# Transformer block: pooling, differential and cross attention, 32-expert mixture

A Trainium2 kernel in Tile, and a series of changes to it. Each change is traced through the code, then its result is given.

`dense` keeps the tokens in `x_sb` and runs pooling, differential attention and cross attention, splitting fp32 operands into F32R `hi` and `lo` parts that `mm3` multiplies in three products. `experts` then loops over `e` from 0 to 32: iteration `e` forms the gate and up products of expert `e`, `down` finishes expert `e - 1`, and `dispatch` prepares expert `e + 2`. Two experts share one set of `sums` tiles, which `combine` multiplies by one-hot matrices into a PSUM `pair` and adds to `x_sb`. Weights stream through 17 `slot` tiles, PSUM holds four `bank` and two `pair` slots, and most tags of pool `mw` have a single slot. Tile orders engines by tracked dependences; in the expert phase `in_order` is on, so `queued` also places each PE instruction that `mm`, `tr` or `when` issues behind the PE instruction written before it.

## The inputs

The reference program's inputs, by name, type and shape:

~~~text
x: float32 [1, 512, 1024]
positions: int32 [1, 512]
mem: float32 [1, 256, 1024]
attn_norm_g: float32 [1, 1024]
w_in: float32 [1, 1024, 2048]
w_pool: float32 [1, 4, 128, 128]
pool_scale: float32 [1, 512]
lambda_q1: float32 [1, 64]
lambda_k1: float32 [1, 64]
lambda_q2: float32 [1, 64]
lambda_k2: float32 [1, 64]
subln_g: float32 [1, 128]
w_out: float32 [1, 1024, 1024]
xattn_norm_g: float32 [1, 1024]
mem_norm_g: float32 [1, 1024]
w_cq: float32 [1, 1024, 1024]
w_ckv: float32 [1, 1024, 2048]
w_co: float32 [1, 1024, 1024]
ffn_norm_g: float32 [1, 1024]
w_router: float32 [1, 1024, 32]
b_router: float32 [1, 32]
w_gu: float32 [1, 32, 1024, 2048]
b_gu: float32 [1, 32, 2048]
w_down: float32 [1, 32, 1024, 1024]
b_down: float32 [1, 32, 1024]
final_norm_g: float32 [1024]
~~~

## The kernel

This version passes the check below. Parts that the changes do not touch are left out, as marked.

~~~python
import math
from contextlib import contextmanager, nullcontext
import numpy as np
import concourse.bass as bass
import concourse.tile as tile
from concourse import mybir
F32 = mybir.dt.float32
F32R = mybir.dt.float32r
BF = mybir.dt.bfloat16
I32 = mybir.dt.int32
U32 = mybir.dt.uint32
AF = mybir.ActivationFunctionType
OP = mybir.AluOpType
AX = mybir.AxisListType
PSUM = bass.MemoryType.PSUM
DRAM = bass.MemoryType.DRAM
P = 128
D = 1024
S = 512
NT = S // P
KT = D // P
MEM = 256
NE = 32
EPS = 1e-5
CAP = 96
MORE = (S - 1) // CAP
ALPHA = 1.702
LIMIT = 7.0
LAM_INIT = 0.8 - 0.6 * math.exp(0.0)
POOL_WINDOWS = (2, 4, 8, 16)
INV_FREQ = [float(np.float32(f)) for f in (
    1.0, 0.19392274, 0.03760603, 0.0072926646, 0.0014142136, 0.0002742482,
    5.3182957e-05, 1.0313385e-05)]
def two_pi_parts():
    rest, parts = 2 * math.pi, []
    for bits in (9, 20, 31):
        q = math.floor(rest * 2 ** bits) / 2 ** bits
        parts.append(q)
        rest -= q
    parts.append(float(np.float32(rest)))
    return parts
class Halves:
    def __init__(self, hi, lo):
        self.hi, self.lo = hi, lo
    def k(self, k):
        return self.hi[k // 4][:, k % 4], self.lo[k // 4][:, k % 4]
class Block:
    def __init__(self, tc, ins, out):
        self.tc, self.nc, self.out = tc, tc.nc, out
        self.todo, self.pe_last, self.in_order, self.pinned = [], {}, False, False
        for k, v in ins.items():
            setattr(self, k, v)
    def later(self, n, fn):
        self.todo.append([n, fn])
    def step(self):
        for t in self.todo:
            t[0] -= 1
        due = [t for t in self.todo if t[0] <= 0]
        self.todo = [t for t in self.todo if t[0] > 0]
        for t in due:
            t[1]()
    def flush(self):
        while self.todo:
            self.todo.pop(0)[1]()
    @contextmanager
    def queued(self):
        if not self.in_order:
            yield
            return
        bb = self.nc.cur_bb
        with self.tc.issue_after(self.pe_last[id(bb)][1]) if id(bb) in self.pe_last else nullcontext():
            yield
        self.pe_last[id(bb)] = bb, next(i for i in reversed(bb.bb.instructions)
                                        if i.engine == mybir.EngineType.PE)
    @contextmanager
    def when(self, flag):
        with self.queued(), self.tc.If(flag):
            yield
    def mm(self, *a, **k):
        with self.queued():
            self.pin(self.nc.tensor.matmul(*a, **k))
    def tr(self, *a):
        with self.queued():
            self.pin(self.nc.tensor.transpose(*a))
    def split(self, hi, lo, src, scale=None):
        nc = self.nc
        if scale is None:
            self.pin(nc.scalar.activation(hi, src, AF.Copy))
            self.pin(nc.vector.tensor_tensor(lo, src, hi.bitcast(F32), op=OP.subtract))
        else:
            nc.scalar.activation(hi, src, AF.Copy, scale=scale)
            nc.vector.scalar_tensor_tensor(lo, src, scale, hi.bitcast(F32), op0=OP.mult,
                                           op1=OP.subtract)
    def mm3(self, ps, lhs, rhs, start, stop):
        (lh, ll), (rh, rl) = lhs, rhs
        mm = self.mm
        mm(ps, lh, rh, start=start, stop=False, skip_group_check=True)
        mm(ps, lh, rl, start=False, stop=False, skip_group_check=True)
        mm(ps, ll, rh, start=False, stop=stop, skip_group_check=True)
    def warm(self, n):
        t = self.bank("warm")
        for _ in range(n):
            self.mm(t[:, :P], self.ones, self.ones, start=True, stop=True)
    def bank(self, name, shape=(P, 512)):
        return self.ps1.tile(list(shape), F32, name=name, tag="bank")
    def pair(self, name, shape=(P, 2, 512)):
        return self.ps2.tile(list(shape), F32, name=name, tag="pair")
    def slot(self, name, shape, dt=F32):
        return self.big.tile(list(shape), dt, name=name, tag="slot")
    def halves(self, name, n=512):
        return Halves(*([self.slot(name + c, [P, 4, n], F32R) for _ in range(2)] for c in "hl"))
    def weights(self, order):
        self.w_order, self.w_raw, self.w_ready = order, [], []
    def w_load(self, cuts=1):
        if self.w_order:
            w, c0, a = self.w_order.pop(0)
            t = self.slot("w", [P, 4, 512])
            v = w[512 * a:512 * a + 512, c0:c0 + 512].rearrange("(k p) n -> p k n", p=P)
            for k in range(0, 4, 4 // cuts):
                self.nc.sync.dma_start(t[:, k:k + 4 // cuts], v[:, k:k + 4 // cuts])
            self.w_raw.append(t)
    def w_split(self):
        if not self.w_raw:
            self.w_load()
        if self.w_raw:
            t = self.w_raw.pop(0)
            hi, lo = self.slot("w_hi", [P, 4, 512], F32R), self.slot("w_lo", [P, 4, 512], F32R)
            for b in range(2):
                c = slice(2 * b, 2 * b + 2)
                self.split(hi[:, c], lo[:, c], t[:, c])
            self.w_ready.append((hi, lo))
    def w_next(self, ahead=1):
        while len(self.w_ready) < 1:
            self.w_split()
        r = self.w_ready.pop(0)
        while len(self.w_ready) < ahead and (self.w_raw or self.w_order):
            self.w_split()
        self.w_load()
        return r
    def pin(self, ins):
        if self.pinned:
            self.tc.keep_in_program_order(ins)
    def rstd(self, ss, n, name, out=None):
        nc = self.nc
        shape = list(ss.shape)
        v, y, t = (self.sm.tile(shape, F32, name=name + c) for c in "vyt")
        nc.vector.tensor_scalar(v, ss, 1.0 / n, EPS, op0=OP.mult, op1=OP.add)
# ... lines 148 to 150 left out
        for k in range(3):
            nc.vector.tensor_tensor(t, y, y, op=OP.mult)
            nc.vector.scalar_tensor_tensor(t, t, -0.5, v, op0=OP.mult, op1=OP.mult)
            o = y if out is None or k < 2 else out
            nc.vector.scalar_tensor_tensor(o, t, 1.5, y, op0=OP.add, op1=OP.mult)
        return o
    def turn(self, x, g, dst, i, a):
        nc = self.nc
        c = slice(i * P, (i + 1) * P)
        pt = self.bank("hT", (P, 4, P))
        for b in range(4):
            self.tr(pt[:, b], x[:, b * P:(b + 1) * P], self.ident)
        t = self.wk.tile([P, 4, P], F32, name="hg", tag="a")
        self.pin(nc.vector.tensor_tensor(t, pt, g[:, 4 * a:4 * a + 4, None].to_broadcast([P, 4, P]), op=OP.mult))
        self.split(dst.hi[a][:, :, c], dst.lo[a][:, :, c], t)
    def squares(self, x, ss):
        t = self.wk.tile([P, D], F32, name="sq", tag="row")
        self.pin(self.nc.scalar.activation(t[:, :x.shape[1]], x, AF.Square, accum_out=ss))
    def gain(self, v, name):
        t = self.dn.tile([P, KT], F32, name=name)
        self.pin(self.nc.sync.dma_start(t, v.rearrange("(k p) -> p k", p=P)))
        return t
    def constants(self):
        nc = self.nc
        c = self.cst
        self.ones = c.tile([P, P], BF, name="ones")
        nc.vector.memset(self.ones, 1.0)
        self.jp = self.dn.tile([P, P], I32, name="jp")
        nc.gpsimd.iota(self.jp, pattern=[[1, P]], base=0, channel_multiplier=-1)
        self.ident = c.tile([P, P], F32, name="ident")
        nc.vector.tensor_scalar(self.ident, self.jp, 0.0, None, op0=OP.is_equal)
    def rotary_tables(self, r):
        nc, sm = self.nc, self.sm
        one = lambda name, shape: sm.tile(shape, F32, name=name, bufs=1)
        pi = sm.tile([NT, P], I32, name="pos_i", tag="odd")
        nc.sync.dma_start(pi, self.positions.rearrange("o (i p) -> (o i) p", p=P))
        pf = sm.tile([NT, P], F32, name="pos_f", tag="odd")
# ... lines 188 to 193 left out
        MAGIC = 1.5 * 2.0 ** 23
# ... lines 195 to 208 left out
        self.cs = self.dn.tile([P, 2, 2, NT, 8], F32, name="cos_sin")
# ... lines 210 to 213 left out
    def rotary(self, dst, src, i, r=None):
# ... lines 215 to 218 left out
        t = self.sm.tile([P, 4, 8, 8], F32, name="rot", bufs=1)
# ... lines 220 to 226 left out
    def accumulators(self, name):
        a = [self.pair(name) for _ in range(2)]
        return [a[i % 2][:, i // 2] for i in range(4)]
# ... lines 230 to 243 left out
    def features_by_piece(self, act, evac, name):
        acc = self.accumulators(name)
        for a in range(2):
            hi, lo = self.w_next()
            for f in range(4):
                c = slice(f * P, (f + 1) * P)
                for b in range(4):
                    self.mm3(acc[f], (hi[:, b, c], lo[:, b, c]), act.k(4 * a + b), a + b == 0, a == 1 and b == 3)
                if a:
                    evac(f, acc[f])
                self.step()
# ... lines 255 to 283 left out
    def dense(self):
# ... lines 285 to 287 left out
        x = self.x_sb = self.cst.tile([P, NT, D], F32, name="x")
        xv = self.x[0].rearrange("(i p) d -> p i d", p=P)
        load_x = lambda i, a: self.pin(nc.sync.dma_start(x[:, i, 512 * a:512 * a + 512],
                                                         xv[:, i, 512 * a:512 * a + 512]))
        self.pinned = True
# ... lines 293 to 307 left out
        ss = self.dn.tile([P, 4, NT], F32, name="sums")
        def turn(n):
            a, i = n // NT, n % NT
            self.turn(x[:, i, 512 * a:512 * a + 512], g1, h, i, a)
        def before(a, i):
# ... lines 313 to 318 left out
            if n == 1:
                self.w_split()
            if n == 3:
                self.rstd(ss[:, 0], D, "rstd", rs[:, 0])
                nc.vector.tensor_scalar(rs[:, 1], rs[:, 0], 0.125, None, op0=OP.mult)
            if n == 5:
                self.pinned = False
        self.warm(24)
        turn(0)
        self.w_split()
        turn(1)
        self.warm(24)
        rs = self.dn.tile([P, 3, NT], F32, name="scales")
        v = self.dn.tile([P, NT, 512], F32, name="v")
        self.tokens_by_piece(h, lambda i, ps: nc.scalar.activation(v[:, i], ps, AF.Copy, scale=rs[:, 0, i:i + 1]),
                             "vps", before, 0)
        m = self.slot("mem_sb", [P, 2, D])
# ... lines 336 to 340 left out
        gm = self.gain(self.mem_norm_g[0], "g_mem")
        mh = Halves(*([t[:, 0:4], t[:, 4:8]] for t in (self.slot("m" + c, [P, KT, MEM], F32R) for c in "hl")))
        for i in range(2):
            t = self.wk.tile([P, D], F32, name="row")
            nc.scalar.activation(t, m[:, i], AF.Copy, scale=rm[:, i:i + 1])
            for a in range(2):
                self.later(2 + i, lambda t=t, i=i, a=a: self.turn(t[:, 512 * a:512 * a + 512], gm, mh, i, a))
        cols = self.columns()
        u = self.slot("u", [P, 4, S])
        rb = self.wk.tile([P, S], F32, name="r_bcast", tag="a")
        one = self.wk.tile([P, P], F32, name="one", tag="a")
        nc.gpsimd.memset(one, 1.0)
        pr = self.bank("r_bcast")
        for i in range(NT):
            t = self.wk.tile([P, P], F32, name="r_diag", tag="turned")
            nc.vector.tensor_scalar(t, ident, rs[:, 0, i:i + 1], None, op0=OP.mult)
            self.mm(pr[:, i * P:(i + 1) * P], one, t, start=True, stop=True)
        nc.scalar.activation(rb, pr, AF.Copy)
        self.features_by_piece(h, lambda f, ps: nc.vector.tensor_tensor(u[:, f], ps, rb, op=OP.mult), "pps")
# ... lines 360 to 364 left out
        def turned(dst, r=None):
            def evac(i, ps):
                t = self.wk.tile([P, 512], F32, name="turned")
                self.rotary(t, ps, i, r)
                def rest():
                    pt = self.bank("qkT", (P, 4, P))
                    for c in range(4):
                        self.tr(pt[:, c], t[:, c * P:(c + 1) * P], ident)
                    o = slice(i * P, (i + 1) * P)
                    self.split(dst[0][:, :, o], dst[1][:, :, o], pt)
                self.later(1, rest)
            return evac
# ... lines 377 to 382 left out
        def start(a, i):
            if (a, i) == (1, 3):
                next(attention)
        self.tokens_by_piece(h, turned(kT, rs[:, 0]), "kps", start)
        next(fill)
        for _ in attention:
            pass
        ck, cv = self.ck, self.cv
        for _ in fill:
            self.step()
        self.flush()
        h2 = Halves([], [])
        def add(c):
            def evac(i, ps):
                xi = x[:, i, 512 * c:512 * c + 512]
                nc.vector.tensor_tensor(xi, ps, xi, op=OP.add)
                self.squares(xi, ss[:, 2 + c, i:i + 1])
                self.later(1, lambda: self.turn(xi, g2, h2, i, c))
            return evac
        for c in range(2):
            for l, n in ((h2.hi, "h2h"), (h2.lo, "h2l")):
                l.append(self.slot(n, [P, 4, S], F32R))
            self.tokens_by_piece(y, add(c), "ops")
# ... lines 406 to 412 left out
        for j in range(2):
            self.features_by_piece(h2, lambda f, ps: self.split(cq.hi[j][:, f], cq.lo[j][:, f], ps), "cqps")
        ckT = [self.slot("ckT" + c, [P, KT, MEM], F32R) for c in "hl"]
        cvs = [self.slot("cvs" + c, [P, 2, D], F32R) for c in "hl"]
        for n in range(2):
            c = slice(4 * n, 4 * n + 4)
            self.split(ckT[0][:, c], ckT[1][:, c], ck[:, c])
        for n in range(2):
            self.split(cvs[0][:, n], cvs[1][:, n], cv[:, n])
        self.flush()
        co = self.cross_attention(cq, ckT, cvs, rs[:, 2])
        self.router_start()
        self.load_gate_up(0)
        for c in range(2):
            def add(i, ps):
                xi = x[:, i, 512 * c:512 * c + 512]
                nc.vector.tensor_tensor(xi, ps, xi, op=OP.add)
                self.logits(i, c)
                if c:
                    nc.scalar.dma_start(self.rows[i * P:(i + 1) * P, :D], x[:, i])
# ... lines 433 to 436 left out
    def columns(self):
        nc = self.nc
        r = self.sm.tile([5, P], F32, name="rows", tag="odd")
        nc.sync.dma_start(r[0:4], self.pool_scale[0].rearrange("(g p) -> g p", p=P))
        nc.sync.dma_start(r[4:5], self.subln_g)
        pt = self.bank("colT")
        self.tr(pt[:, :5], r, self.ident[:5, :5])
        c = self.cols = self.dn.tile([P, 5], F32, name="cols")
        nc.vector.tensor_copy(c[:, 0:4], pt[:, 0:4])
        nc.vector.tensor_scalar(c[:, 4:5], pt[:, 4:5], 1.0 - LAM_INIT, None, op0=OP.mult)
        return c
    def lambdas(self):
        nc = self.nc
        l = self.wk.tile([P, 4, 64], F32, name="lams", tag="turned")
        for i, v in enumerate((self.lambda_q1, self.lambda_k1, self.lambda_q2, self.lambda_k2)):
            nc.sync.dma_start(l[:, i], v[0].partition_broadcast(P))
        lv = l.rearrange("p (a b) f -> p a b f", b=2)
        t = lv[:, :, 0]
        nc.vector.tensor_tensor(t, t, lv[:, :, 1], op=OP.mult)
        e = self.sm.tile([P, 2], F32, name="lame")
        nc.vector.tensor_reduce(e, t, axis=AX.X, op=OP.add)
        nc.scalar.activation(e, e, AF.Exp)
        self.lam = self.dn.tile([P, 1], F32, name="lam")
        nc.vector.tensor_tensor(self.lam, e[:, 0:1], e[:, 1:2], op=OP.subtract)
        nc.vector.tensor_scalar(self.lam, self.lam, LAM_INIT, None, op0=OP.add)
    def pooling(self, u, cols, y):
        nc = self.nc
        y.hi[0], y.lo[0] = self.slot("y_h", [P, 4, S], F32R), self.slot("y_l", [P, 4, S], F32R)
        wp = self.wk.tile([P, 4, P], F32, name="w_pool", tag="turned")
        nc.sync.dma_start(wp, self.w_pool[0].rearrange("g c d -> c g d"))
        wps = self.dn.tile([P, 2, 4, P], F32R, name="wp_s")
        self.split(wps[:, 0], wps[:, 1], wp)
        ti = self.sm.tile([P, 16], F32, name="ti", bufs=1)
# ... lines 470 to 473 left out
        for g, w in enumerate(POOL_WINDOWS):
            a = ug = u[:, g]
            for h in (1, 2, 4, 8)[:g + 1]:
                b = self.wk.tile([P, S], F32, name="win", tag="turned")
# ... lines 478 to 480 left out
            mt = self.wk.tile([P, S], F32, name="mixed", tag="a")
# ... lines 482 to 485 left out
            mx = self.wk.tile([P, 2, S], F32R, name="mx", tag="pr")
            self.split(mx[:, 0], mx[:, 1], mt)
            def rest(g=g, mx=mx):
                ps = self.bank("yp")
                self.mm3(ps, (wps[:, 0, g], wps[:, 1, g]), (mx[:, 0], mx[:, 1]), True, True)
                self.split(y.hi[0][:, g], y.lo[0][:, g], ps, scale=cols[:, g:g + 1])
            self.later((2, 4, 5, 7)[g], rest)
    def to_ck(self, j):
        return lambda f, ps: self.nc.scalar.activation(self.ck[:, 4 * j + f:4 * j + f + 2], ps, AF.Copy)
    def to_cv(self, j):
        return lambda i, ps: self.nc.scalar.activation(self.cv[:, i, 512 * j:512 * j + 512], ps, AF.Copy)
    def fillers(self, mh):
        for j in range(2):
            yield from self.memory_keys(mh, self.to_ck(j))
        self.cv = self.slot("cv", [P, 2, D])
        yield from self.memory_values(mh, self.to_cv(0))
    def diff_attention(self, qT, kT, v, y, scale, fill):
        nc = self.nc
        o_ps = {}
        def scores(qb, h):
# ... lines 506 to 517 left out
            mx = self.sm.tile([P, 2], F32, name="mx")
            pr = self.wk.tile([P, 2, 512], F32, name="pr")
            sums = self.sm.tile([P, 2], F32, name="sums")
# ... lines 521 to 534 left out
        def turn(qb, h, pr):
            at = self.bank("aT", (P, 4, P))
            for b in range(qb + 1):
                self.tr(at[:, b], pr[:, 0, b * P:(b + 1) * P], self.ident)
            a = self.wk.tile([P, 4, P], F32, name="a")
            nc.scalar.activation(a[:, :qb + 1], at[:, :qb + 1], AF.Copy)
            self.later(1, lambda: weigh(qb, h, a))
        def weigh(qb, h, a):
# ... lines 543 to 548 left out
            if h == (0, 3)[qb > 0]:
                o = o_ps.pop(qb)
                sq = self.wk.tile([P, 4, P], F32, name="sq", tag="turned")
                nc.scalar.activation(sq, o, AF.Square)
                ss = self.sm.tile([P, 4], F32, name="oss")
                nc.vector.tensor_reduce(ss, sq, axis=AX.X, op=OP.add)
                r = self.rstd(ss, P, "orstd")
                on = self.wk.tile([P, 4, P], F32, name="on", tag="turned")
                nc.vector.tensor_tensor(on, o, r[:, :, None].to_broadcast([P, 4, P]), op=OP.mult)
                self.later(2, lambda: out(qb, on))
        def out(qb, on):
            pt = self.bank("oT", (P, 4, P))
            for h in range(4):
                self.tr(pt[:, h], on[:, h], self.ident)
            q = slice(qb * P, (qb + 1) * P)
            self.split(y.hi[1][:, :, q], y.lo[1][:, :, q], pt, scale=self.cols[:, 4:5])
# ... lines 565 to 575 left out
    def cross_attention(self, cq, ckT, cv, scale):
# ... lines 577 to 579 left out
        def scores(i):
            t = slice(i * P, (i + 1) * P)
            pr = self.wk.tile([P, 4, MEM], F32, name="cp", tag="row")
            sums = self.sm.tile([P, 4], F32, name="csum")
            mx = self.sm.tile([P, 4], F32, name="cmx")
# ... lines 585 to 604 left out
        def turn(i, pr):
            t = slice(i * P, (i + 1) * P)
            for a in range(2):
                pt = self.bank("pT", (P, 4, P))
                for b in range(4):
                    self.tr(pt[:, b], pr[:, 2 * a + b // 2, (b % 2) * P:(b % 2) * P + P], self.ident)
                self.split(pT.hi[a][:, :, t], pT.lo[a][:, :, t], pt)
# ... lines 612 to 637 left out
    def moe_constants(self):
        nc, c, jp = self.nc, self.cst, self.jp
        self.before = c.tile([P, P], BF, name="before")
        nc.vector.tensor_scalar(self.before, jp, 0.0, None, op0=OP.is_gt)
        self.iota1 = c.tile([P, 2 * P], BF, name="iota1")
# ... lines 643 to 646 left out
        self.iota_e = c.tile([P, NE], F32, name="iota_e")
        nc.gpsimd.iota(self.iota_e, pattern=[[1, NE]], base=0, channel_multiplier=0,
                       allow_small_or_imprecise_dtypes=True)
        self.tv = c.tile([P, NT, NE, 6], BF, name="tv")
        pc = self.sm.tile([P, 1], F32, name="pc", bufs=1)
# ... lines 652 to 657 left out
        self.iota_t = c.tile([P, S], F32, name="iota_t")
        nc.gpsimd.iota(self.iota_t, pattern=[[1, S]], base=0, channel_multiplier=0,
                       allow_small_or_imprecise_dtypes=True)
        self.iota_s = c.tile([P, CAP], F32, name="iota_s")
        nc.gpsimd.iota(self.iota_s, pattern=[[1, CAP]], base=1, channel_multiplier=0,
                       allow_small_or_imprecise_dtypes=True)
        self.bits = c.tile([1, 2, 16], F32, name="bits")
# ... lines 665 to 672 left out
        self.bias = c.tile([P, D], F32R, name="bias")
# ... lines 674 to 676 left out
        m = self.sm.tile([P, 64], I32, name="pick_i", bufs=1)
        nc.vector.tensor_scalar(m, jp[:, 0:64], 63, None, op0=OP.bitwise_and)
        self.pick = c.tile([P, 3, 2, 2, NE], F32R, name="pick")
# ... lines 680 to 683 left out
    def router_start(self):
        nc, c = self.nc, self.cst
        self.g3 = c.tile([P, KT], F32, name="g_ffn")
        nc.sync.dma_start(self.g3, self.ffn_norm_g[0].rearrange("(p j) -> p j", p=P))
        gk = self.gain(self.ffn_norm_g[0], "g_ffn_k")
        wr = self.wk.tile([P, KT, NE], F32, name="w_router", tag="turned")
        nc.sync.dma_start(wr, self.w_router[0].rearrange("(k p) e -> p k e", p=P))
        self.wr = self.dn.tile([P, KT, NE], F32, name="w_router_g")
        nc.gpsimd.tensor_tensor(self.wr, wr, gk[:, :, None].to_broadcast([P, KT, NE]), op=OP.mult)
        self.pl = self.bank("logit", (P, NT, P))
        self.ss = c.tile([P, 2, NT], F32, name="x_ss")
        self.br = self.dn.tile([P, NE], F32, name="b_router")
        nc.sync.dma_start(self.br, self.b_router[0].partition_broadcast(P))
        self.rows = self.dr.tile([S, D + 8], F32, name="x_rows")
    def logits(self, i, c):
# ... lines 699 to 701 left out
        def turn():
            pt = self.bank("h3T", (P, 4, P))
            for b in range(4):
                self.tr(pt[:, b], x[:, b * P:(b + 1) * P], self.ident)
            hT = self.wk.tile([P, 4, P], F32, name="h3T", tag="turned")
            nc.scalar.activation(hT, pt, AF.Copy)
            self.later(1, lambda: multiply(hT))
        def multiply(hT):
            for b in range(4):
                self.mm(self.pl[:, i, :NE], hT[:, b], self.wr[:, 4 * c + b], start=i + c + b == 0,
                        stop=c == 1 and b == 3, skip_group_check=True)
        self.later(2, turn)
    def route(self):
        nc, x, c = self.nc, self.x_sb, self.cst
        ss = self.sm.tile([P, NT], F32, name="ss_x")
        nc.vector.tensor_tensor(ss, self.ss[:, 0], self.ss[:, 1], op=OP.add)
        self.rs = c.tile([P, NT], F32, name="rs")
        self.rstd(ss, D, "rstd_x", self.rs)
        t = self.wk.tile([P, D], F32, name="route", tag="row")
        r8 = c.tile([P, NT, 8], F32, name="rs8")
        nc.scalar.activation(r8, self.rs[:, :, None].to_broadcast([P, NT, 8]), AF.Copy)
        nc.scalar.dma_start(self.rows[:, D:].rearrange("(i p) o -> p i o", p=P), r8)
        lg = self.gate = c.tile([P, NT, NE], F32, name="gate")
        nc.vector.tensor_tensor(lg, self.pl[:, :, :NE], self.rs[:, :, None].to_broadcast([P, NT, NE]), op=OP.mult)
        nc.vector.tensor_tensor(lg, lg, self.br[:, None, :].to_broadcast([P, NT, NE]), op=OP.add)
        self.top = c.tile([P, NT, 8], F32, name="top")
# ... lines 728 to 736 left out
        sel = self.sel = c.tile([P, NT, NE], BF, name="sel")
# ... lines 738 to 748 left out
        self.slot_no = c.tile([P, NT, NE], F32, name="slot_no")
        nc.vector.scalar_tensor_tensor(self.slot_no, pp[:, :, :NE], 1.0, sel, op0=OP.add, op1=OP.mult)
    def gates(self):
        nc, g = self.nc, self.gate
        all_e = lambda t: t.to_broadcast([P, NT, NE])
        self.tc.keep_in_program_order(
            nc.vector.tensor_tensor(g, g, all_e(self.top[:, :, 0:1]), op=OP.subtract))
        nc.scalar.activation(g, g, AF.Exp)
        nc.vector.tensor_tensor(g, g, self.sel, op=OP.mult)
        den = self.ms.tile([P, NT, 1], F32, name="top_d", bufs=1)
        nc.vector.tensor_reduce(den[:, :, 0], g, axis=AX.X, op=OP.add)
        nc.vector.reciprocal(den, den)
        nc.vector.tensor_tensor(g, g, all_e(den), op=OP.mult)
        rest = self.ms.tile([P, NT, NE], F32, name="gate_r", bufs=1)
        tv = self.tv
        nc.vector.tensor_copy(tv[:, :, :, 2], self.gate)
        nc.vector.tensor_tensor(rest, self.gate, tv[:, :, :, 2], op=OP.subtract)
        nc.vector.tensor_copy(tv[:, :, :, 3], rest)
        nc.vector.tensor_tensor(tv[:, :, :, 4], rest, tv[:, :, :, 3], op=OP.subtract)
    def count(self):
# ... lines 769 to 772 left out
        f = self.ms.tile([1, 2, 16], F32, name="flags")
        nc.vector.scalar_tensor_tensor(f, pc[0:1, :NE].rearrange("p (a k) -> p a k", a=2), 64.5, self.bits,
                                       op0=OP.is_gt, op1=OP.mult)
        w = self.ms.tile([1, 2], F32, name="flag_w")
        nc.vector.tensor_reduce(w, f, axis=AX.X, op=OP.add)
        self.words = self.cst.tile([1, 2], I32, name="words")
        nc.vector.tensor_copy(self.words, w)
        self.word = [nc.tensor.value_load(self.words[0:1, k:k + 1]) for k in range(2)]
        self.left = self.cst.tile([P, MORE, NE], F32, name="left")
        for b in range(MORE):
            nc.vector.tensor_scalar(self.left[:, b], pc[:, :NE], CAP * (b + 1) + 0.5, None, op0=OP.is_gt)
        n = self.ms.tile([1, 1], F32, name="more_f")
        nc.vector.tensor_reduce(n, self.left[0:1].rearrange("p b e -> p (b e)"), axis=AX.X, op=OP.add)
        self.more = self.cst.tile([1, 1], I32, name="more")
        nc.vector.tensor_copy(self.more, n)
    def flag(self, e):
        return (self.word[e // 16] & (1 << (e % 16))) > 0
    def load_down_biases(self):
        raw = [self.mw.tile([P, 512], F32, name="b_down_raw", tag=t, bufs=1) for t in ("g512", "s512")]
        v = self.b_down[0].rearrange("e (h n) -> h e n", h=2)
        for k in range(3):
            for h in range(2):
                self.nc.scalar.dma_start(raw[h][32 * k:32 * k + 32], v[h])
        return raw
    def round_down_biases(self, raw):
        nc, keep = self.nc, self.tc.keep_in_program_order
        bd = [self.mw.tile([P, 512], F32R, name="b_down", tag=t, bufs=1)[:96] for t in ("aT4", "ohc")]
        for b, r in zip(bd, raw):
            keep(nc.scalar.activation(b, r[:96], AF.Copy))
            keep(nc.vector.tensor_tensor(b[32:64], r[32:64], b[32:64].bitcast(F32), op=OP.subtract))
        return bd
    def down_biases(self, bd):
        nc, mw = self.nc, self.mw
        pt = self.bank("gT")
        for i in range(NT):
            self.tr(pt[:NE, i * P:(i + 1) * P], self.gate[:, i], self.ident)
        gt = mw.tile([96, S], F32R, name="gT", tag="oh", bufs=1)
        nc.scalar.activation(gt[0:32], pt[:NE], AF.Copy)
        nc.vector.tensor_copy(gt[32:64], gt[0:32].bitcast(F32))
        nc.vector.tensor_tensor(gt[64:96], pt[:NE], gt[0:32].bitcast(F32), op=OP.subtract)
        return bd, gt
    def one_hots(self, pt, slot_no, tv):
        nc = self.nc
        oh = self.mw.tile([P, NT, 2 * P], BF, name="oh", bufs=1)
        for i in range(NT):
            nc.vector.tensor_scalar(oh[:, i], self.iota1, slot_no[:, i], None, op0=OP.is_equal)
        for l in range(2):
            for i in range(NT):
                self.mm(pt[:, l], oh[:, i, l * P:(l + 1) * P], tv[:, i], start=i == 0, stop=i == NT - 1)
    def slots(self, pt, n):
        nc = self.nc
        t = self.ms.tile([P, n, 2, 6], F32, name="slots")
        nc.vector.tensor_copy(t, pt)
        tok = self.ms.tile([P, n, 2], F32, name="tok", bufs=5)
        nc.vector.scalar_tensor_tensor(tok, t[:, :, :, 1], float(P), t[:, :, :, 0], op0=OP.mult, op1=OP.add)
        gat = self.ms.tile([P, n, 2], F32, name="gat", bufs=5)
        nc.vector.tensor_tensor(gat, t[:, :, :, 2], t[:, :, :, 3], op=OP.add)
        nc.vector.tensor_tensor(gat, gat, t[:, :, :, 4], op=OP.add)
        gi = self.ms.tile([CAP, n], I32, name="gi", bufs=5)
# ... lines 832 to 835 left out
    def dispatch(self, e0, n):
        pt = self.bank("slots", (P, n, 2, 6))
        for e in range(e0, e0 + n):
            self.one_hots(pt[:, e - e0], self.slot_no[:, :, e:e + 1], self.tv[:, :, e])
        return self.slots(pt, n)
    def gather(self, gi, name="xg"):
        nc = self.nc
        xg = self.mw.tile([CAP, D + 8], F32, name="xg", bufs=1)
        nc.gpsimd.indirect_dma_start(out=xg, out_offset=None, in_=self.rows,
                                     in_offset=bass.IndirectOffsetOnAxis(ap=gi, axis=0))
        return xg
    def normed(self, xg):
        self.tc.keep_in_program_order(
            self.nc.scalar.activation(xg[:, :D], xg[:, :D], AF.Copy, scale=xg[:, D:D + 1]))
        return xg[:, :D].rearrange("s (q j) -> s j q", j=KT)
    def to_features(self, xg):
        nc = self.nc
        xT = self.mw.tile([P, KT, CAP], F32, name="xT", bufs=1)
        pt = self.pair("xgT", (P, KT, P))
        for j in range(KT):
            self.tr(pt[:, j, :CAP], xg[:, j], self.ident[:CAP, :CAP])
        for a in range(2):
            c = slice(4 * a, 4 * a + 4)
            nc.vector.tensor_tensor(xT[:, c], pt[:, c, :CAP], self.g3[:, c, None].to_broadcast([P, 4, CAP]),
                                    op=OP.mult)
        return xT
    def first_features(self):
        nc = self.nc
        oh = self.mw.tile([P, NT, CAP], F32, name="oh0", tag="oh", bufs=1)
        xT = self.mw.tile([P, KT, CAP], F32, name="xT", bufs=1)
        for i in range(NT):
            nc.vector.tensor_scalar(oh[:, i], self.iota_s, self.slot_no[:, i, 0:1], self.rs[:, i:i + 1],
                                    op0=OP.is_equal, op1=OP.mult)
        self.gates()
        for a in range(2):
            pt = self.bank("xgT", (P, 4, P))
            for j in range(4):
                for i in range(NT):
                    xj = self.x_sb[:, i].rearrange("t (q j) -> t j q", j=KT)
                    self.mm(pt[:, j, :CAP], xj[:, 4 * a + j], oh[:, i], start=i == 0, stop=i == NT - 1)
            c = slice(4 * a, 4 * a + 4)
            nc.vector.tensor_tensor(xT[:, c], pt[:, :, :CAP], self.g3[:, c, None].to_broadcast([P, 4, CAP]),
                                    op=OP.mult)
        return xT
    def load_gate_up(self, e, n=KT):
        v = self.w_gu[0, e].rearrange("(p j) n -> p j n", p=P)
        for j in range(len(self.gu.setdefault(e, [])), n):
            if e == 1 and j in (5, 6):
                t = self.mw.tile([P, 2 * D], F32, name="gu", tag=f"sums{j - 5}", bufs=1)
            else:
                t = self.slot("gu", [P, 2 * D])
            self.nc.sync.dma_start(t, v[:, j])
            self.gu[e].append(t)
    def load_down(self, e):
        v = self.w_down[0, e].rearrange("(j p b) n -> p j (b n)", p=P, b=2)
        self.dnw[e] = []
        for j in range(4):
            t = self.slot("dnw", [P, 2 * D])
            self.nc.sync.dma_start(t, v[:, j])
            self.dnw[e].append(t)
    def swiglu(self, gate, up, n):
        nc, mw = self.nc, self.mw
        g = mw.tile([P, n], F32, name="g", tag=f"g{n}", bufs=1)
        nc.vector.tensor_scalar(g, gate, LIMIT, None, op0=OP.min)
        s = mw.tile([P, n], F32, name="s", tag=f"s{n}", bufs=1)
        nc.scalar.activation(s, g, AF.Sigmoid, scale=ALPHA)
        nc.vector.tensor_scalar(up, up, LIMIT, -LIMIT, op0=OP.min, op1=OP.max)
        nc.vector.scalar_tensor_tensor(up, up, 1.0, g, op0=OP.add, op1=OP.mult)
        r = lambda t: t.rearrange("s (j p b) -> s j p b", p=P, b=2)
        nc.vector.tensor_tensor(g.rearrange("s (j b p) -> s j p b", p=P, b=2), r(up), r(s), op=OP.mult)
        return g
    def biases(self, pick):
        nc = self.nc
        mm = self.mm
        lh = self.mw.tile([P, 3, P], F32R, name="lh", bufs=1)
        nc.vector.tensor_copy(lh.rearrange("p v (q s) -> p (v q) s", s=32),
                              pick.bitcast(F32).to_broadcast([P, 12, 32]))
        pa = self.pair("gu1")
        for g in range(2):
            mm(pa[:, g], lh[:, 0], self.bias[:, 512 * g:512 * g + 512], start=True, stop=False,
               skip_group_check=True)
        pc = self.bank("gu2", (P, 2, 256))
        bv = self.bias.rearrange("p (g q c) -> p g q c", g=2, q=2)
        for q in range(2):
            mm(pc, lh[:, 1 + q], bv[:, :, q], start=q == 0, stop=False, skip_group_check=True)
        return pa, pc
    def gate_up1(self, pa, xT, w, j):
        for g in range(2):
            for h in range(2):
                c = D * g + 512 * h
                self.mm(pa[64 * h:64 * h + 64, g], xT[:, j, 0:64], w[:, c:c + 512], start=False,
                                      stop=j == KT - 1, skip_group_check=True)
    def gate_up2(self, pc, xT, w, j):
        w = w.rearrange("p (g c) -> p g c", g=2)
        for q in range(4):
            self.mm(pc[32 * q:32 * q + 32], xT[:, j, 64:96], w[:, :, 256 * q:256 * q + 256],
                                  start=False, stop=j == KT - 1, skip_group_check=True)
    def turn_act(self, act, n):
        nc = self.nc
        pt = self.bank("actT", (P, 4, P))
        for c in range(n):
            self.tr(pt[:, c], act[:, c * P:(c + 1) * P], self.ident)
        aT = self.mw.tile([P, n, P], F32, name=f"aT{n}", bufs=1)
        nc.scalar.activation(aT, pt[:, :n], AF.Copy)
        return aT
    def sums(self):
        y = self.mw.tile([P, 2, 2, 512], F32R, name="ya", tag="sums0", bufs=1)
        t = self.mw.tile([P, 4, 512], F32R, name="yb", tag="sums1", bufs=1)
        ohc = self.mw.tile([P, S], F32R, name="ohc", bufs=1)
        return (y[:, 0], t[:, 2]), (t[:, 0:2], ohc), (y[:, 1], t[:, 3])
    def down(self, aT, aT2, dn, gat, tok, cond, a, c, last=False):
        (ya, oha), (yb, ohc) = a, c
        nc, mw = self.nc, self.mw
        pd = [self.bank("down1") for _ in range(2)] if last else [self.bank("down1")] * 2
        pe = self.bank("down2", (P, 256))
        def first(h):
            for c in range(4):
                w = dn[2 * h + c // 2]
                for o in range(2):
                    k = D * (c % 2) + 512 * o
                    self.mm(pd[o][64 * o:64 * o + 64], aT[:, c, 64 * h:64 * h + 64], w[:, k:k + 512],
                            start=h == 0 and c == 0, stop=h == 1 and c == 3, skip_group_check=True)
        def second(q, b):
            for o in range(4):
                k = D * b + 256 * o
                self.mm(pe[32 * o:32 * o + 32], aT2[:, b, 32 * q:32 * q + 32], dn[q][:, k:k + 256],
                        start=q + b == 0, stop=q == 3 and b == 1, skip_group_check=True)
        nc.vector.tensor_scalar(oha, self.iota_t, tok[:, 0:1], None, op0=OP.is_equal)
        nc.vector.tensor_scalar(ohc, self.iota_t[0:64], tok[0:64, 1:2], None, op0=OP.is_equal)
# ... lines 965 to 968 left out
        for q in range(4):
            r, c = slice(32 * q, 32 * q + 32), slice(256 * (q % 2), 256 * (q % 2) + 256)
            self.split(yb[0:32, q // 2, c], yb[32:64, q // 2, c], pe[r], scale=gat[r, 1:2])
        first(0)
        first(1)
        for h in range(2):
            r = slice(64 * h, 64 * h + 64)
            self.split(ya[0:64, h], ya[64:P, h], pd[h][r], scale=gat[r, 0:1])
    def combine(self, i, parts):
        nc = self.nc
        self.add_sums(i, self.sum_up(i, self.pair("comb"), parts, True, True))
    def sum_up(self, i, ps, parts, start, stop):
        t = slice(i * P, (i + 1) * P)
        for h in range(2):
            for k, (y, oh) in enumerate(parts):
                self.mm(ps[:, h], oh[:, t], y[h] if isinstance(y, list) else y[:, h], start=start and k == 0, stop=stop and k == len(parts) - 1,
                        skip_group_check=True)
        return ps
    def add_sums(self, i, ps):
        xi = self.x_sb[:, i].rearrange("p (c n) -> p c n", c=2)
        self.nc.vector.tensor_tensor(xi, ps, xi, op=OP.add)
    def experts(self):
        nc = self.nc
        disp, xTs, xgs = {}, {}, {}
        def gather(e):
            xgs[e] = self.gather(disp[e][0])
        def slots(e):
            return [t[:, 0] for t in disp[e][1:]]
        xTs[0] = self.first_features()
        acts, parts, xg = {}, {}, None
        pick = self.pick.rearrange("p v h q e -> p (v h q) e")
        for e in range(NE + 1):
            if e == 0:
                biases = self.load_down_biases()
            if e == 1:
                biases = self.down_biases(biases)
                for i in range(NT):
                    self.combine(i, [biases])
            if 0 < e < NE - 2:
                disp[e + 2] = self.dispatch(e + 2, 1)
            if 0 < e < NE:
                xTs[e] = self.to_features(xg)
            if e:
                aT = [self.turn_act(t, n) for t, n in zip(acts.pop(e - 1), (4, 2))]
            if e < NE:
                gu = self.gu.pop(e)
                cond = lambda e=e: self.when(self.flag(e))
                if e + 1 < NE:
                    self.load_gate_up(e + 1)
                    if e:
                        gather(e + 1)
                self.load_down(e)
                xT = xTs.pop(e)
                pa, pc = self.biases(pick[:, :, e:e + 1])
                for j in range(KT):
                    self.gate_up1(pa, xT, gu[j], j)
                    if e == 0 and j == 0:
                        self.count()
                    if e == 0 and j == 1:
                        disp[1] = self.dispatch(1, 1)
                        gather(1)
                    if j == 3 and e % 2 and e > 2:
                        for i in range(NT):
                            self.combine(i, parts[e // 2 - 1])
                    if j == 3 or e == 0 and j in (1, 5):
                        with cond():
                            for k in range(j - 1 if e == 0 else 0, j + 1):
                                self.gate_up2(pc, xT, gu[k], k)
                    if e == 0 and j == 2:
                        disp[2] = self.dispatch(2, 1)
                    if j == 5 and e == 0:
                        disp[0] = self.dispatch(0, 1)
                        biases = self.round_down_biases(biases)
                    if j == 6 and e + 1 < NE:
                        xg = self.normed(xgs.pop(e + 1))
                act = self.swiglu(pa[:, 0], pa[:, 1], 512)
                with cond():
                    for k in range(4 if e else 6, KT):
                        self.gate_up2(pc, xT, gu[k], k)
                acts[e] = act, self.swiglu(pc[:, 0], pc[:, 1], 256)
            if e:
                f = e - 1
                r = slice(64 * (f % 2), 64 * (f % 2) + 64)
                if f % 2 == 0:
                    parts[f // 2] = self.sums()
                p = parts[f // 2]
                self.down(*aT, self.dnw.pop(f), *slots(f), lambda f=f: self.when(self.flag(f)),
                          p[2 * (f % 2)], [t[r] for t in p[1]], last=e == NE)
        self.finish(parts[NE // 2 - 1])
        self.overflow()
    def finish(self, parts):
# ... lines 1060 to 1062 left out
        ss = self.ms.tile([P, NT], F32, name="ss")
        t = [self.slot("y_t", [P, 2, D]) for _ in range(2)]
        ps = [self.sum_up(i, self.pair("comb"), parts[:-1], True, False) for i in range(2)]
        x, r = self.x_sb, []
        for i in range(NT):
            if i < 2:
                self.sum_up(i, ps[i], parts[-1:], False, True)
                self.add_sums(i, ps[i])
            else:
# ... lines 1072 to 1084 left out
    def overflow(self):
        nc, mw, ms = self.nc, self.mw, self.ms
        order = ms.tile([P, MORE, NE], F32, name="order", bufs=1)
        nc.gpsimd.iota(order, pattern=[[NE, MORE], [1, NE]], base=0, channel_multiplier=0,
                       allow_small_or_imprecise_dtypes=True)
        base = ms.tile([P, MORE, NE], F32, name="base", bufs=1)
        nc.gpsimd.iota(base, pattern=[[CAP, MORE], [0, NE]], base=CAP, channel_multiplier=0,
                       allow_small_or_imprecise_dtypes=True)
        rows = ms.tile([P, 12], F32, name="w_rows", bufs=1)
# ... lines 1094 to 1100 left out
        with self.tc.For_i(0, n, 1):
# ... lines 1102 to 1104 left out
            first = ms.tile([P, 1], F32, name="first", bufs=1)
# ... lines 1106 to 1108 left out
            own = ms.tile([P, NE], F32, name="own", bufs=1)
            nc.vector.tensor_reduce(own, key.rearrange("p b e -> p e b"), axis=AX.X, op=OP.add)
            nc.vector.tensor_tensor(key, key, base, op=OP.mult)
            low = ms.tile([P, 1], F32, name="low", bufs=1)
# ... lines 1113 to 1115 left out
            slot_no = ms.tile([P, NT, 1], F32, name="own_slot", bufs=1)
            nc.vector.tensor_reduce(slot_no[:, :, 0], t, axis=AX.X, op=OP.add)
            nc.vector.tensor_scalar(slot_no, slot_no, low, None, op0=OP.subtract)
            tv = ms.tile([P, NT, 6], BF, name="own_tv", bufs=1)
# ... lines 1120 to 1125 left out
            pick = ms.tile([P, 12, 1], F32, name="own_pick", bufs=1)
# ... lines 1127 to 1131 left out
            e = ms.tile([P, 1], F32, name="own_e", bufs=1)
            nc.vector.tensor_reduce(e, own, axis=AX.X, op=OP.add)
            at = ms.tile([P, 12], F32, name="own_rows", bufs=1)
# ... lines 1135 to 1138 left out
            ati = ms.tile([P, 12], I32, name="own_rows_i", bufs=1)
# ... lines 1140 to 1160 left out
    def run(self):
        tc = self.tc
        self.gu, self.dnw = {}, {}
        with tc.tile_pool(name="cst", bufs=1) as self.cst, \
                tc.tile_pool(name="big", bufs=17) as self.big, \
                tc.tile_pool(name="ps1", bufs=4, space=PSUM) as self.ps1, \
                tc.tile_pool(name="ps2", bufs=2, space=PSUM) as self.ps2, \
                tc.tile_pool(name="dram", bufs=1, space=DRAM) as self.dr:
            with tc.tile_pool(name="dn", bufs=1) as self.dn, \
                    tc.tile_pool(name="wk", bufs=2) as self.wk, \
                    tc.tile_pool(name="sm", bufs=2) as self.sm:
                self.dense()
            with tc.tile_pool(name="mw", bufs=2) as self.mw, \
                    tc.tile_pool(name="ms", bufs=2) as self.ms:
# ... lines 1175 to 1177 left out
_INS = ['x', 'positions', 'mem', 'attn_norm_g', 'w_in', 'w_pool', 'pool_scale', 'lambda_q1',
# ... lines 1179 to 1181 left out
def kernel(**inputs):
# ... lines 1183 to 1186 left out
    for name in _INS:
        a = np.ascontiguousarray(inputs[name])
        arrays[f"in_{name}_dram"] = a
        args[name] = nc.dram_tensor(f"in_{name}_dram", a.shape, mybir.dt.from_np(a.dtype),
                                    kind="ExternalInput").ap()
    out = nc.dram_tensor("out_0_dram", (1, S, D), F32, kind="ExternalOutput").ap()
# ... lines 1193 to 1197 left out
~~~

## The check

Each version is built for the chip and then run in the instruction-level simulator with its race detector on. The run must end, and the outputs must be finite and agree with the reference within bounds. A version can fail by a data race (a PSUM bank conflict among them), a semaphore race, a deadlock, NaN or inf, wrong values, a read of memory that it has not written, or a refusal by the build. The simulator fills memory that was never written with NaN and refuses most reads of bytes that still belong to an earlier tile. Tile gives a tile its slot at its first write; tiles of one tag take their slots in the order in which the code first writes them, while other ready work may be reordered; a deadlock over slots is found when the kernel is built.

## Change 1, to the kernel above

~~~diff
--- before.py
+++ after.py
@@ -82,11 +82,11 @@
     def tr(self, *a):
         with self.queued():
             self.pin(self.nc.tensor.transpose(*a))
-    def split(self, hi, lo, src, scale=None):
+    def split(self, hi, lo, src, scale=None, lo_engine=None):
         nc = self.nc
         if scale is None:
             self.pin(nc.scalar.activation(hi, src, AF.Copy))
-            self.pin(nc.vector.tensor_tensor(lo, src, hi.bitcast(F32), op=OP.subtract))
+            self.pin((lo_engine or nc.vector).tensor_tensor(lo, src, hi.bitcast(F32), op=OP.subtract))
         else:
             nc.scalar.activation(hi, src, AF.Copy, scale=scale)
             nc.vector.scalar_tensor_tensor(lo, src, scale, hi.bitcast(F32), op0=OP.mult,
@@ -119,7 +119,7 @@
             for k in range(0, 4, 4 // cuts):
                 self.nc.sync.dma_start(t[:, k:k + 4 // cuts], v[:, k:k + 4 // cuts])
             self.w_raw.append(t)
-    def w_split(self):
+    def w_split(self, first=False):
         if not self.w_raw:
             self.w_load()
         if self.w_raw:
@@ -127,7 +127,7 @@
             hi, lo = self.slot("w_hi", [P, 4, 512], F32R), self.slot("w_lo", [P, 4, 512], F32R)
             for b in range(2):
                 c = slice(2 * b, 2 * b + 2)
-                self.split(hi[:, c], lo[:, c], t[:, c])
+                self.split(hi[:, c], lo[:, c], t[:, c], lo_engine=self.nc.gpsimd if b and not first else None)
             self.w_ready.append((hi, lo))
     def w_next(self, ahead=1):
         while len(self.w_ready) < 1:
@@ -325,7 +325,7 @@
                 self.pinned = False
         self.warm(24)
         turn(0)
-        self.w_split()
+        self.w_split(True)
         turn(1)
         self.warm(24)
         rs = self.dn.tile([P, 3, NT], F32, name="scales")
@@ -418,7 +418,7 @@
             c = slice(4 * n, 4 * n + 4)
             self.split(ckT[0][:, c], ckT[1][:, c], ck[:, c])
         for n in range(2):
-            self.split(cvs[0][:, n], cvs[1][:, n], cv[:, n])
+            self.split(cvs[0][:, n], cvs[1][:, n], cv[:, n], lo_engine=nc.gpsimd)
         self.flush()
         co = self.cross_attention(cq, ckT, cvs, rs[:, 2])
         self.router_start()
@@ -1008,6 +1008,9 @@
                 disp[e + 2] = self.dispatch(e + 2, 1)
             if 0 < e < NE:
                 xTs[e] = self.to_features(xg)
+            if e % 2 and e > 2:
+                for i in range(NT):
+                    self.combine(i, parts[e // 2 - 1])
             if e:
                 aT = [self.turn_act(t, n) for t, n in zip(acts.pop(e - 1), (4, 2))]
             if e < NE:
@@ -1027,9 +1030,6 @@
                     if e == 0 and j == 1:
                         disp[1] = self.dispatch(1, 1)
                         gather(1)
-                    if j == 3 and e % 2 and e > 2:
-                        for i in range(NT):
-                            self.combine(i, parts[e // 2 - 1])
                     if j == 3 or e == 0 and j in (1, 5):
                         with cond():
                             for k in range(j - 1 if e == 0 else 0, j + 1):
~~~

Some `lo` subtractions of `split` move to `nc.gpsimd`, in `w_split` and for `cvs`, and the `combine` of `parts[e // 2 - 1]` moves from `j == 3` to just before `turn_act`. Two things are to be checked: whether every operand of the moved subtractions lies in SBUF and is ordered against its other accesses, and whether `parts[e // 2 - 1]` is complete and still held at the new point.

In `w_split` the tiles `t`, `hi` and `lo` come from `self.slot`, pool `big`, which is opened without `space=PSUM`. `cv` and `cvs` are `slot` tiles too. The Trainium skill's PSUM page bars GpSimd from PSUM, and no moved operand lies there; calls whose `src` is a PSUM tile, such as the one in `turn` inside `cross_attention`, keep `nc.vector`. With `b` = 1 the subtraction covers chunks 2:4 and Vector keeps 0:2, so the writes are disjoint. `hi` is written by `nc.scalar.activation` first; that read-after-write, and the matmuls' later read of `lo`, are tracked dependences across engines.

Pair k holds experts 2k and 2k + 1, whose `down` calls end iterations 2k + 1 and 2k + 2. At `e` = 2k + 3 the index `e // 2 - 1` is k, so both are written before the new point. The next `sums()` comes at the end of that same iteration, so the single `sums0`, `sums1` and `ohc` slots still hold pair k. `gu1` of iteration `e` is not open yet at the new point, so `comb` can rotate through the two `pair` slots. Odd `e` from 3 to 31 adds pairs 0–14 once each, and `finish` takes pair 15.

Verdict: it passes the check.

Result: the version passed the check.

## Change 2, to the kernel above

~~~diff
--- before.py
+++ after.py
@@ -1027,9 +1027,9 @@
                     if e == 0 and j == 1:
                         disp[1] = self.dispatch(1, 1)
                         gather(1)
-                    if j == 3 and e % 2 and e > 2:
+                    if j == 3 and e % 2:
                         for i in range(NT):
-                            self.combine(i, parts[e // 2 - 1])
+                            self.combine(i, parts[e // 2 - 1] if e > 2 else [biases])
                     if j == 3 or e == 0 and j in (1, 5):
                         with cond():
                             for k in range(j - 1 if e == 0 else 0, j + 1):
~~~

The `combine` at `j == 3` now also runs at `e == 1`, with `[biases]` in place of a pair's parts, and the existing `combine(i, [biases])` after `down_biases` stays. Two things are to be checked: whether the down biases enter `x_sb` exactly once, and whether `gT` and the `b_down` tiles keep their `oh`, `aT4` and `ohc` slots until their last read without blocking `dispatch(3, 1)` or `turn_act`.

At `e == 1` the kept loop adds `[biases]` right after `down_biases`. At `j == 3` the test `e % 2` holds, and `parts[e // 2 - 1] if e > 2 else [biases]` selects `[biases]` again. `add_sums` accumulates, so the bias would be added twice. That is a fault of values, but the slots stop the build before anything runs.

`gT` sits under tag `oh` with `bufs=1`, and its last reader is now the matmul of the `j == 3` `combine`. Between the two loops `dispatch(3, 1)` calls `one_hots`, which writes a new `oh` tile.

The circle: that write needs the one `oh` slot, held by `gT`, with none free. The matmuls of `dispatch(3, 1)` need the write. `mm` passes through `queued`, which places each PE instruction behind `pe_last`, so the `j == 3` `combine` stands behind those matmuls. Only that `combine` frees `gT`. The `b_down` tiles keep `aT4` and `ohc` for the same `combine`, so `turn_act` and `down` wait too; their PE consumers come after `j == 3`, and it is `oh` that closes the circle.

Verdict: it deadlocks.

Result: the version deadlocked.

~~~text
DeadlockException: Deadlock detected!
Tile lh_4195 (needed by I-4196, InstTensorCopy from kernel.py::911) is waiting for a slot of tag 'lh' (without tag= or offset=, a tile's tag is its name) of pool 'mw' (bufs=1); all of that tag's slots are held by lh_3939.
Tile yb_4049 (needed by I-4290, InstTensorScalarPtr from kernel.py::963) is waiting for a slot of tag 'sums1' of pool 'mw' (bufs=1); all of that tag's slots are held by gu_3616.
Tile ohc_4050 (needed by I-4291, InstTensorScalarPtr from kernel.py::964) is waiting for a slot of tag 'ohc' (without tag= or offset=, a tile's tag is its name) of pool 'mw' (bufs=1); all of that tag's slots are held by b_down_3798.
[cut]
~~~

## Change 3, on top of change 1

~~~diff
--- before.py
+++ after.py
@@ -1008,9 +1008,6 @@
                 disp[e + 2] = self.dispatch(e + 2, 1)
             if 0 < e < NE:
                 xTs[e] = self.to_features(xg)
-            if e % 2 and e > 2:
-                for i in range(NT):
-                    self.combine(i, parts[e // 2 - 1])
             if e:
                 aT = [self.turn_act(t, n) for t, n in zip(acts.pop(e - 1), (4, 2))]
             if e < NE:
~~~

The loop before `turn_act` that calls `combine` on `parts[e // 2 - 1]` for odd `e` above 2 is removed. Two things are to be checked: whether the sums of every expert pair, not only the pair passed to `finish`, are still added to `x_sb`, and whether the `sums0`, `sums1` and `ohc` slots are released, after all uses of the old pair, before the next `sums()` tiles are written.

`parts[f // 2]` is created by `self.sums()` when `f` = `e - 1` is even and filled by two `down` calls, ending iterations 2k + 1 and 2k + 2 for pair k. `down` puts its results into the `ya` and `yb` tiles, not into `x_sb`. They reach `x_sb` when `sum_up` multiplies them by the one-hot tiles and `add_sums` adds the product. In the version it starts from, the loop for odd `e` from 3 to 31 did that for pairs 0 to 14. With it removed, the one `combine` call in `experts` is the one with `[biases]` at `e == 1`, and `finish` gets `parts[NE // 2 - 1]`, pair 15. The sums of experts 0–29 are computed and never added; of the sums that the loop forms, only those of experts 30 and 31 arrive.

The slots raise no stall. The accessors of an old pair are now its one-hot writes and the `split` instructions that write `ya` and `yb`. Once these finish, the single `sums0`, `sums1` and `ohc` slots pass to the next pair, which overwrites sums that no matmul has read. `finish` then takes an `x_sb` without fifteen of the sixteen pairs.

Verdict: it gives wrong values.

Result: the version gave wrong values.

~~~text
output 0 (1, 512, 1024): relative error 1.008e+00 (under 2e-2 is asked for); farthest at (0, 118, 450): 19.980287551879883 for -20.250225067138672
~~~

## Change 4, to the kernel above

~~~diff
--- before.py
+++ after.py
@@ -1002,8 +1002,6 @@
                 biases = self.load_down_biases()
             if e == 1:
                 biases = self.down_biases(biases)
-                for i in range(NT):
-                    self.combine(i, [biases])
             if 0 < e < NE - 2:
                 disp[e + 2] = self.dispatch(e + 2, 1)
             if 0 < e < NE:
@@ -1027,9 +1025,9 @@
                     if e == 0 and j == 1:
                         disp[1] = self.dispatch(1, 1)
                         gather(1)
-                    if j == 3 and e % 2 and e > 2:
+                    if j == 3 and e % 2:
                         for i in range(NT):
-                            self.combine(i, parts[e // 2 - 1])
+                            self.combine(i, parts[e // 2 - 1] if e > 2 else [biases])
                     if j == 3 or e == 0 and j in (1, 5):
                         with cond():
                             for k in range(j - 1 if e == 0 else 0, j + 1):
~~~

The `combine` of the down biases moves from right after `down_biases` to `j == 3` of the `e == 1` iteration, sharing the loop that combines earlier pairs. Two things are to be checked: whether `gT` and the `b_down` tiles can hold their `oh` and `aT4` slots until that point while `dispatch(3, 1)` and `turn_act` write new tiles of those tags, and whether each odd `e` combines the right source exactly once.

`down_biases` writes `gT` under tag `oh`, `bufs=1`, at the top of iteration 1. The only matmuls that read it now stand at `j == 3`. Before them the code has `dispatch(3, 1)`, since `0 < e < NE - 2` holds, and its `one_hots` writes a new tile under `oh`. Step by step: the `tensor_scalar` into the new `oh` waits for the one slot, which `gT` holds. The `one_hots` matmuls wait for that `tensor_scalar`. `mm` and `tr` issue through `queued`, whose `issue_after` places each PE instruction behind `pe_last`, so the transposes of `to_features`, the matmuls of `biases` and `gate_up1`, and then the `combine` wait behind them. `gT` is released only after that `combine`. One slot, one holder, and the holder's last reader is behind the waiter.

`b_down` in `aT4` delays the activation of `turn_act`, but the product that needs `aT` is in `down`, after `j == 3`, so this tag alone closes no circle. The selection itself is right: `[biases]` once at `e == 1`, then `parts[e // 2 - 1]` once per odd `e`. The schedule never reaches it.

Verdict: it deadlocks.

Result: the version deadlocked.

~~~text
DeadlockException: Deadlock detected!
Tile lh_4179 (needed by I-4180, InstTensorCopy from kernel.py::911) is waiting for a slot of tag 'lh' (without tag= or offset=, a tile's tag is its name) of pool 'mw' (bufs=1); all of that tag's slots are held by lh_3923.
Tile yb_4033 (needed by I-4274, InstTensorScalarPtr from kernel.py::963) is waiting for a slot of tag 'sums1' of pool 'mw' (bufs=1); all of that tag's slots are held by gu_3616.
Tile ohc_4034 (needed by I-4275, InstTensorScalarPtr from kernel.py::964) is waiting for a slot of tag 'ohc' (without tag= or offset=, a tile's tag is its name) of pool 'mw' (bufs=1); all of that tag's slots are held by b_down_3798.
[cut]
~~~
